# A change to a kernel

A Trainium2 kernel in raw Bass for eight cores. Each change is traced through the code before it is run; then its result is given, and at the end why.

## The inputs

From the reference program:

~~~python
D_MODEL = 1024
BATCH = 8
SEQ = 4096
DEPTH = 2
N_EVEN = (DEPTH + 1) // 2
N_ODD = DEPTH // 2
RMS_EPS = 1e-5
LN_EPS = 1e-5
D_FF = 4 * D_MODEL
GM_WIDTH = D_MODEL
GM_GROUPS = 8
GM_CH = GM_WIDTH // GM_GROUPS
GM_CHUNK = 128
SSM_D_INNER = D_MODEL
SSM_HEADDIM = 64
SSM_HEADS = SSM_D_INNER // SSM_HEADDIM
SSM_GROUPS = 4
SSM_STATE = 128
SSM_CONV = 4
SSD_CHUNK = 128
SSM_CONV_DIM = SSM_D_INNER + 2 * SSM_GROUPS * SSM_STATE
IN_EVEN = 2 * GM_WIDTH + SSM_D_INNER + SSM_CONV_DIM + SSM_HEADS
MIX_EVEN = GM_WIDTH + SSM_D_INNER
ATTN_HEADS = 16
ATTN_KV_HEADS = 2
ATTN_HEAD_DIM = 64
ATTN_WINDOW = 128
ATTN_BLOCK = ATTN_WINDOW
QKV_DIM = (ATTN_HEADS + 2 * ATTN_KV_HEADS) * ATTN_HEAD_DIM
kernel_name = "hybrid_gmlp_ssd_swa_sinks"
def setup_inputs(seed: int = 0) -> dict:
    key = jax.random.key(seed)
    ks = jax.random.split(key, 24)
    nrm = jax.random.normal
    f32 = jnp.float32
    dt0 = jnp.exp(jax.random.uniform(ks[10], (N_EVEN, SSM_HEADS), f32, np.log(1e-3), np.log(1e-1)))
    return {
        "x": nrm(ks[0], (BATCH, SEQ, D_MODEL), f32),
        "norm_mix_g": 1.0 + 0.02 * nrm(ks[1], (DEPTH, D_MODEL), f32),
        "norm_mlp_g": 1.0 + 0.02 * nrm(ks[2], (DEPTH, D_MODEL), f32),
        "final_norm_g": 1.0 + 0.02 * nrm(ks[3], (D_MODEL,), f32),
        "w_in_even": nrm(ks[4], (N_EVEN, D_MODEL, IN_EVEN), f32) * D_MODEL ** -0.5,
        "w_out_even": nrm(ks[5], (N_EVEN, MIX_EVEN, D_MODEL), f32) * MIX_EVEN ** -0.5,
        "gm_ln_g": 1.0 + 0.02 * nrm(ks[6], (N_EVEN, GM_WIDTH), f32),
        "gm_ln_b": 0.02 * nrm(ks[7], (N_EVEN, GM_WIDTH), f32),
        "gm_w_s": nrm(ks[8], (N_EVEN, GM_GROUPS, GM_CHUNK, GM_CHUNK), f32) * 0.5 * GM_CHUNK ** -0.5,
        "gm_b_s": 1.0 + 0.02 * nrm(ks[9], (N_EVEN, GM_GROUPS, GM_CHUNK), f32),
        "ssm_conv_w": nrm(ks[11], (N_EVEN, SSM_CONV, SSM_CONV_DIM), f32) * SSM_CONV ** -0.5,
        "ssm_conv_b": 0.02 * nrm(ks[12], (N_EVEN, SSM_CONV_DIM), f32),
        "ssm_dt_bias": dt0 + jnp.log(-jnp.expm1(-dt0)),
        "ssm_a_log": jnp.log(jax.random.uniform(ks[13], (N_EVEN, SSM_HEADS), f32, 1.0, 16.0)),
        "ssm_d": 1.0 + 0.1 * nrm(ks[14], (N_EVEN, SSM_HEADS), f32),
        "ssm_norm_g": 1.0 + 0.02 * nrm(ks[15], (N_EVEN, SSM_D_INNER), f32),
        "w_qkv": nrm(ks[16], (N_ODD, D_MODEL, QKV_DIM), f32) * D_MODEL ** -0.5,
        "b_qkv": 0.02 * nrm(ks[17], (N_ODD, QKV_DIM), f32),
        "w_o": nrm(ks[18], (N_ODD, ATTN_HEADS * ATTN_HEAD_DIM, D_MODEL), f32) * (ATTN_HEADS * ATTN_HEAD_DIM) ** -0.5,
        "b_o": 0.02 * nrm(ks[19], (N_ODD, D_MODEL), f32),
        "attn_sinks": 0.5 * nrm(ks[20], (N_ODD, ATTN_HEADS), f32),
        "w_up": nrm(ks[21], (DEPTH, D_MODEL, D_FF), f32) * D_MODEL ** -0.5,
        "w_down": nrm(ks[22], (DEPTH, D_FF, D_MODEL), f32) * D_FF ** -0.5,
    }
~~~

## The kernel

This version passes the check below. Parts that the changes do not touch are left out, as marked.

~~~python
import numpy as np
from contextlib import ExitStack
import concourse.bass as bass
import concourse.mybir as mybir
from concourse.bass_utils import run_bass_kernel_spmd
F32 = mybir.dt.float32
BF16 = mybir.dt.bfloat16
AF = mybir.ActivationFunctionType
ALU = mybir.AluOpType
AX = mybir.AxisListType
PP_GMIX0, PP_GMLP0, PP_GMIX1, PP_GMLP1 = 0, 8, 16, 24
PP_CONVW, PP_CONVB, PP_BQ, PP_BK, PP_NG, PP_LNG, PP_LNB = 32, 96, 112, 120, 121, 129, 137
NPP = 145
BC_GF, BC_BO, BC_BV, BC_DTB, BC_ALOG, BC_DSK, BC_SINK = 0, 1024, 2048, 2176, 2192, 2208, 2224
NBC = 2240
# ... lines 16 to 19 left out
NWM, NWD = 4, 2
# ... lines 21 to 24 left out
    def at(self, t, k=0):
        return self.sem, (t * self.per + k + 1) * self.unit
    def inc(self, t, k=0):
        assert self.given == t * self.per + k, (self.given, t, k)
        self.given += 1
        return self.sem, self.unit
# ... lines 31 to 41 left out
def plan():
    pts = []
    def add(name, side=0, first=(), last=()):
        pts.append([name, list(first), list(last), side])
    for oc in range(16):
        add("cv%d" % oc, 1 if oc >= 4 and oc not in (5, 8) else 0, [oc // 4] if oc % 4 == 0 else [], [oc // 4] if oc % 4 == 3 else [])
    for i in range(8):
        add("z%d" % i, 0, [M_Z + i // 4] if i % 4 == 0 else [], [M_Z + i // 4] if i % 4 == 3 else [])
    for i in range(8):
        add("u%d" % i, 0, [M_U + i // 4] if i % 4 == 0 else [], [M_U + i // 4] if i % 4 == 3 else [])
    for i in range(8):
        add("v%d" % i, 2 if i == 7 else 0, [M_V + i] if i < 2 else [], [M_V + i - 6] if i >= 6 else [])
    for g in range(8):
        add("gm%d" % g, 1 if g in (2, 5) else 0)
    for s in range(1, 5):
        for g in range(4):
            add("s%d%d" % (s, g), 0 if (s, g) in ((1, 0), (4, 3)) else 1)
    for tc in range(4):
        add("wo%d" % tc, 0, range(M_WOUT, M_WOUT + 4) if tc == 0 else [], range(M_WOUT, M_WOUT + 4) if tc == 3 else [])
    add("ab", 4)
# ... lines 62 to 68 stand in the diff
    for n in range(34):
        add("at%d" % n, 1 if n < 32 and n % 4 else 0)
    for i in range(5):
        add("tl%d" % i, 1 if i < 4 else 0, [M_WO, M_WO + 1] if i == 0 else [], [M_WO, M_WO + 1] if i == 3 else [])
# ... lines 73 to 97 left out
def build(NT=8):
    nc = bass.Bass("TRN2", target_bir_lowering=False)
    st = ExitStack()
    nidx = norm_order(NT)
# ... lines 102 to 105 left out
    def sig(name, per, unit=1):
        return Sig(nc, st, name, per, unit)
    x_d = dram("x", [4096, 1024], F32, "ExternalInput")
    out_d = dram("out", [4096, 1024], F32, "ExternalOutput")
    w_in_d = dram("w_in", [1024, 5136], F32, "ExternalInput")
# ... lines 111 to 116 left out
    bc_d = dram("bc", [1, NBC], F32, "ExternalInput")
# ... lines 118 to 132 left out
    blk_m = [cut(w_in_d[:, c:c + 512]) for c in (3072, 3584, 4096, 4608, 2048, 2560, 0, 512, 1024, 1536)]
# ... lines 134 to 154 left out
    gains = sb("gains", [128, 40], F32)
    bc = sb("bc_sb", [128, 1, NBC], F32)
    ident_bf = sb("ident_bf", [128, 128], BF16)
    triu_f = sb("triu_f", [128, 128], F32)
# ... lines 159 to 162 left out
    gmWT = sb("gmWT", [128, 8, 128], BF16)
    gmR = sb("gmR", [128, 8, 128], F32)
    wdt = sb("wdt", [128, 8, 16], BF16)
    identD = sb("identD", [128, 16, 128], BF16)
# ... lines 167 to 174 left out
    vtok = sb("vtok", [128, 5, 128], BF16)
# ... lines 176 to 182 left out
    junk = sb("junk", [128, 1024], BF16)
    K = 1024
    SCR_BYTES = 60 * K
    scr = sb("scr", [128, SCR_BYTES // 2], BF16)
    def sview(off, shape, dt):
        n = 1
        for s in shape:
            n *= s
        nb = n * (4 if dt == F32 else 2)
        assert off % 4 == 0 and off + nb <= SCR_BYTES, (off, nb)
        v = scr[:, off // 2:(off + nb) // 2]
        if dt == F32:
            v = v.bitcast(F32)
        if len(shape) == 2:
            return v.rearrange("p (a b) -> p a b", b=shape[1])
        if len(shape) == 3:
            return v.rearrange("p (a b c) -> p a b c", b=shape[1], c=shape[2])
        return v
    guT = sview(0, [8, 512], BF16)
    xcT = sview(8 * K, [16, 512], BF16)
    wT = [sview(8 * K + i * 4 * K, [16, 128], BF16) for i in range(2)]
    xtok = sview(24 * K, [4, 1024], BF16)
    mixB = sview(24 * K, [4, 8, 128], BF16)
    Btok = sview(32 * K, [4, 512], BF16)
    sz = sview(36 * K, [4, 1024], BF16)
    vn = sview(44 * K, [4, 1024], BF16)
    t1 = [sview(44 * K + i * 4 * K, [1024], F32) for i in range(2)]
    gv = sview(52 * K, [2, 1024], F32)
    Eb = [yTm[:, 4 + 2 * i:6 + 2 * i, :].rearrange("p a b -> p (a b)").bitcast(F32) for i in range(2)]
    aR = sview(56 * K, [512], F32)
    acc = [sview(52 * K + i * 2 * K, [512], F32) for i in range(4)]
    xw = [yTm[:, 2 * i:2 * i + 2, :].rearrange("p a b -> p (a b)") for i in range(2)]
    qT = sview(0, [8, 512], BF16)
    aoT = sview(8 * K, [4, 8, 128], BF16)
    Pb = [sview(16 * K + i * K, [2, 256], BF16) for i in range(2)]
    PT = [sview(18 * K + i * K, [4, 128], BF16) for i in range(2)]
    attn = [sview(20 * K + i * 2 * K, [1024], BF16) for i in range(2)]
# ... lines 220 to 229 stand in the diff
    def bank16(b):
        return pairs[b // 2][:].bitcast(BF16)[:, (b % 2) * 1024:(b % 2 + 1) * 1024]
    def ppc(c):
        return pp[:, c:c + 1]
    def bcv(c, n):
        return bc[:, 0, c:c + n]
    def hs(a):
# ... lines 237 to 243 stand in the diff
    d_cast = [sig("d_cast%d" % i, 1, 16) for i in range(NWD)]
    d_fill = [sig("d_fill%d" % i, 1, 16) for i in range(NWD)]
    d_kept = [sig("d_kept%d" % i, 1, 16) for i in range(NWD)]
    x_in = [sig("x_in%d" % i, 2, 16) for i in range(2)]
    h_in = sig("h_in", 1, 16)
    o_out = [sig("o_out%d" % i, 1, 16) for i in range(4)]
    set_pool = sig("set_pool", 1)
    set_dve = sig("set_dve", 1)
    set_act = sig("set_act", 1)
    gm_tr = sig("gm_tr", 1)
    gm_wt = sig("gm_wt", 1)
    gm_rs = sig("gm_rs", 1)
    gm_r = sig("gm_r", 1)
# ... lines 257 to 263 left out
    v_nyt = sig("v_nyt", 1)
# ... lines 265 to 337 left out
    def view_m(t, b):
        return ring_m[(t * NBM + b) % NWM][:, 0:8 * cols_m[b]].rearrange("p (k c) -> p k c", c=cols_m[b])
    def view_d(t, b):
        return ring_d[(t * NBD + b) % NWD][:].rearrange("p (k c) -> p k c", c=512)
    def ready_m(t, b):
# ... lines 343 to 345 left out
        if t == 0:
            return m_cast[i % NWM].at(i // NWM)
        return m_fill[i % NWM].at(i // NWM - len(range(i % NWM, NBM, NWM)))
# ... lines 349 to 376 left out
    def hidden_free(t, u, L):
        q, r = divmod(u, 16)
# ... lines 379 to 397 stand in the diff
                sp.dma_start(out=out_d[t * 512 + c * 128:t * 512 + (c + 1) * 128, :], in_=h[t % 2][:, c, :]).then_inc(*o_out[c].inc(t))
        def keep_m(b):
            sp.wait_ge(*ready_m(0, b))
            n = 8 * cols_m[b]
            sp.dma_start(out=wscr_m[b, :, 0:n], in_=ring_m[b % NWM][:, 0:n]).then_inc(*m_kept[b % NWM].inc(b // NWM))
        def keep_d(b):
            sp.wait_ge(*ready_d(0, b))
            sp.dma_start(out=wscr_d[b], in_=ring_d[b % NWD][:]).then_inc(*d_kept[b % NWD].inc(b // NWD))
        def refill_m(t, b):
            i = t * NBM + b + NWM
            t2, b2 = divmod(i, NBM)
            if 0 < t2 < NT:
                sp.wait_ge(*m_kept[b2 % NWM].at(b2 // NWM))
                if t == 0:
                    sp.wait_ge(*m_kept[b % NWM].at(b // NWM))
                sp.wait_ge(*used_m(t, b))
                n = 8 * cols_m[b2]
                sp.dma_start(out=ring_m[i % NWM][:, 0:n], in_=wscr_m[b2, :, 0:n]).then_inc(*m_fill[i % NWM].inc(i // NWM - len(range(i % NWM, NBM, NWM))))
        def refill_d(t, b):
            i = t * NBD + b + NWD
            t2, b2 = divmod(i, NBD)
            if 0 < t2 < NT:
                sp.wait_ge(*d_kept[b2 % NWD].at(b2 // NWD))
                if t == 0:
                    sp.wait_ge(*d_kept[b % NWD].at(b // NWD))
                sp.wait_ge(*used_d(t, b))
                sp.dma_start(out=ring_d[i % NWD][:], in_=wscr_d[b2]).then_inc(*d_fill[i % NWD].inc(i // NWD - len(range(i % NWD, NBD, NWD))))
        def side(t, u):
            b = mlp_unit(u)[1]
            if t == 0 and NT > 1 and u == mlp_first_unit(b):
# ... lines 428 to 438 stand in the diff
                    for b in FIRST[name]:
                        keep_m(b)
                for b in LAST[name]:
                    refill_m(t, b)
                if t:
# ... lines 444 to 450 stand in the diff
                        load_x(t + 1, 1 + int(name[2:]) // 8)
                if name == "tl4":
                    if t:
                        store_out(t - 1)
                    if t + 1 < NT:
                        load_h(t + 1)
        for u in range(64):
            side(NT - 1, u)
        store_out(NT - 1)
# ... lines 460 to 467 stand in the diff
        pool.memset(mhalf[:], -0.5)
        pool.memset(sel[:], 0.0)
        pool.memset(dtA3[:], 0.0)
        pool.memset(maskf, 0.0).then_inc(*set_pool.inc(0))
        pool.wait_ge(*set_pool.at(0))
        pool.affine_select(out=ident_f, in_=ident_f, pattern=[[-1, 128]], compare_op=ALU.is_equal, fill=0.0, base=0, channel_multiplier=1)
        pool.affine_select(out=triu_f[:], in_=triu_f[:], pattern=[[1, 128]], compare_op=ALU.is_ge, fill=0.0, base=0, channel_multiplier=-1)
        pool.affine_select(out=mnegf, in_=mnegf, pattern=[[1, 128]], compare_op=ALU.is_ge, fill=NEG, base=0, channel_multiplier=-1)
# ... lines 476 to 482 stand in the diff
        pool.memset(maskb0[:, 0:128], NEG)
        pool.memset(prevT[:], 0.0)
        pool.memset(prev_bf[:], 0.0)
# ... lines 486 to 493 stand in the diff
                pool.wait_ge(*m_kept[b % NWM].at(b // NWM - 1))
            pool.dma_start(out=view_m(0, b), in_=blk_m[b]).then_inc(*m_cast[b % NWM].inc(b // NWM))
# ... lines 496 to 501 left out
        def pt(t, name):
            if t == 0:
                for b in LAST[name]:
                    if b + NWM < NBM:
                        cast_m(b + NWM)
                if name == "tl0":
                    for b in range(NWD):
                        cast_d(b)
            if t:
                for u in SIDE[name]:
                    side(t - 1, u)
                if name == "tl4":
                    final(t - 1, 3)
# ... lines 515 to 520 left out
        def rsqrt(out, in_, n, eps):
            pool.tensor_scalar(out=in_, in0=in_, scalar1=eps, scalar2=None, op0=ALU.add).then_inc(*g_eps.inc(g_eps.given))
            pool.wait_ge(*g_eps.at(g_eps.given - 1))
            return pool.tensor_tensor(out=out, in0=in_, in1=mhalf[:, 0:n], op=ALU.pow)
        def norm_r(q, t, c):
            i = nidx[q, t, c]
            pool.wait_ge(*a_nsq.at(i))
            rsqrt(nrs[:, i % 4:i % 4 + 1], nss[:, i % 4:i % 4 + 1], 1, 1024.0 * EPS).then_inc(*g_nrs.inc(i))
# ... lines 529 to 534 left out
        for c in range(4):
            norm_r("a", 0, c)
        for t in range(NT):
            for name in NAMES:
                if name[0] == "v" and int(name[1]) % 2:
                    tc = int(name[1]) // 2
                    pool.wait_ge(*v_mv.at(t, tc))
# ... lines 542 to 549 stand in the diff
                    pool.wait_ge(*a_u.at(t, g))
                    pool.tensor_tensor(out=guT[:, g, :], in0=acc[g % 2], in1=guT[:, g, :], op=ALU.mult).then_inc(*g_gm.inc(t, g))
                elif name[0] == "s":
                    tc, g = int(name[1]) - 1, int(name[2])
                    if g == 0:
# ... lines 555 to 560 left out
                        pool.tensor_tensor(out=hs(xw[tc % 2]), in0=hs(xtok[:, tc, :]), in1=bc16(dts[:, 9, tc * 16:(tc + 1) * 16]), op=ALU.mult).then_inc(*g_xw.inc(t, tc))
                    if g == 1:
# ... lines 563 to 567 left out
                        pool.tensor_tensor(out=hs(prevT[:]), in0=hs(prevT[:]), in1=bc16(dts[:, 8, tc * 16:(tc + 1) * 16]), op=ALU.mult).then_inc(*g_pm.inc(t, tc))
                    if g == 3:
                        pool.wait_ge(*v_pa.at(t, tc))
                        pool.wait_ge(*p_z.at(t, tc))
# ... lines 572 to 579 stand in the diff
                elif name[:2] == "at" and int(name[2:]) % 8 == 4:
                    if t + 1 < NT:
                        norm_r("a", t + 1, int(name[2:]) // 8)
                elif name[:2] == "tl" and name != "tl0":
                    norm_r("d", t, int(name[2]) - 1)
                if name == "tl0":
                    pool.wait_ge(*p_pv.at(t, 31))
                    pool.tensor_copy(out=kT[:, 0:128], in_=kT[:, 512:640]).then_inc(*g_kv.inc(t, 0))
                    pool.tensor_copy(out=vtok[:, 0, :], in_=vtok[:, 4, :]).then_inc(*g_kv.inc(t, 1))
                pt(t, name)
        for u in range(64):
            side(NT - 1, u)
# ... lines 592 to 603 stand in the diff
            if free:
                pe.wait_ge(*free)
            if i >= 2:
                pe.wait_ge(*v_nyt.at(i - 2))
            for j in range(8):
                m = pe.transpose(out=bank16(3 if q == "a" else 4 + i % 2)[:, j * 128:(j + 1) * 128], in_=ys[i % 2][:, j * 128:(j + 1) * 128], identity=ident_bf[:])
            m.then_inc(*p_nt.inc(i))
        def unit(t, u, L):
            q, blk, what = mlp_unit(u)
            r = u % 16
            if L:
# ... lines 615 to 617 left out
                elif t:
                    pe.wait_ge(*added(t - 1, 62 + u, 1))
                elif u == 0:
                    pe.wait_ge(*gm_r.at(7))
            else:
                w, ready, bk = view_m(t, M_MLP + blk), ready_m(t, M_MLP + blk), bank(u % 4)
# ... lines 624 to 627 left out
            if u == 0:
                pe.wait_ge(*v_nyt.at(nidx["d" if L else "b", t, 3]))
# ... lines 630 to 637 left out
        def pt(t, name):
            if t:
# ... lines 640 to 646 stand in the diff
                if oc % 4 == 0:
                    pe.wait_ge(*ready_m(t, M_XBC + oc // 4))
                if oc == 0:
                    pe.wait_ge(*v_nyt.at(nidx["a", t, 3]))
# ... lines 651 to 653 left out
                elif t:
                    pe.wait_ge(*v_wp.at(t - 1, 4 + oc))
# ... lines 656 to 666 stand in the diff
                    m.then_inc(*p_dt.inc(t))
                if t and oc == 1:
                    norm_t("d", t - 1, 3)
                pt(t, "cv%d" % oc)
            for i in range(8):
                n, tc = divmod(i, 4)
                w = view_m(t, M_Z + n)
# ... lines 674 to 685 left out
                if i < 4:
# ... lines 687 to 690 left out
                    for j in range(8):
                        m = pe.transpose(out=bank16(4 + i % 2)[:, j * 128:(j + 1) * 128], in_=xcT[:, j, cs], identity=ident_bf[:])
                    m.then_inc(*p_xt.inc(t, i))
                elif i < 6:
                    pe.wait_ge(*a_xc.at(t, 11))
                    pe.wait_ge(*a_xt.at(t, i - 2))
                    for c in range(2):
                        cs = slice((2 * (i - 4) + c) * 128, (2 * (i - 4) + c + 1) * 128)
# ... lines 699 to 704 stand in the diff
                if i % 4 == 0:
                    pe.wait_ge(*ready_m(t, M_U + i // 4))
# ... lines 707 to 710 left out
                if i == 4:
                    pe.wait_ge(*v_dt.at(t, 5))
                    pe.wait_ge(*a_bt.at(t, 1))
                    for tc in range(4):
                        pe.matmul(bank(4)[:, tc * 16:(tc + 1) * 16], lhsT=triu_f[:], rhs=dtA3[:, tc, 0:16], start=True, stop=True)
                    for tc in range(4):
                        m = pe.matmul(bank(4)[:, 64 + tc * 16:64 + (tc + 1) * 16], lhsT=triu_f[:, 127:128].to_broadcast([128, 128]), rhs=dtA3[:, tc, 0:16], start=True, stop=True)
                    m.then_inc(*p_ac.inc(t, 0))
                    for tc in range(4):
                        m = pe.matmul(bank(5)[0:96, tc * 128:(tc + 1) * 128], lhsT=dtA3[:, tc, :], rhs=triu_f[:], start=True, stop=True)
                    m.then_inc(*p_ac.inc(t, 1))
                pt(t, "u%d" % i)
            for i in range(8):
                tc, n = divmod(i, 2)
                w = view_m(t, M_V + n)
# ... lines 726 to 807 left out
            for tc in range(4):
                for n in range(2):
# ... lines 810 to 816 left out
                    elif i == 2:
                        pe.wait_ge(*v_t.at(t, 10))
                    elif i >= 3:
                        pe.wait_ge(*v_wo.at(t, i - 3))
                    pe.wait_ge(*v_mb.at(t, tc))
                    for k in range(16):
                        w = view_m(t, M_WOUT + 2 * n + k // 8)
# ... lines 824 to 828 left out
                if tc:
                    norm_t("b", t, tc - 1, free=v_pa.at(t, 3))
                pt(t, "wo%d" % tc)
            pt(t, "ab")
# ... lines 833 to 842 stand in the diff
                if i % 4 == 0:
                    pe.wait_ge(*ready_m(t, M_QKV + i // 4))
                if i == 0:
                    pe.wait_ge(*v_nyt.at(nidx["c", t, 3]))
# ... lines 847 to 851 left out
            w = view_m(t, M_QKV + 2)
# ... lines 853 to 863 left out
            def heads_t(tc):
                pe.wait_ge(*v_at.at(t, tc))
                pe.wait_ge(*v_pt.at(t, 8 * tc + 9 if tc < 3 else 31))
                for j in range(8):
                    m = pe.transpose(out=bank16(3)[:, j * 128:(j + 1) * 128], in_=attn[tc % 2][:, j * 128:(j + 1) * 128], identity=ident_bf[:])
# ... lines 869 to 871 left out
            for n in range(34):
                if n < 32:
                    tc, hd, e = heads(n)
# ... lines 875 to 883 left out
                if n >= 2:
                    i = n - 2
                    tc, hd, e = heads(i)
                    pe.wait_ge(*v_pt.at(t, i))
                    if i % 8 == 0:
                        pe.wait_ge(*(v_at.at(t, tc - 1) if tc else v_nyt.at(nidx["c", t, 3])))
# ... lines 890 to 893 left out
                if 0 <= n - 1 < 32:
# ... lines 895 to 902 left out
                    if i % 8 == 7 and t + 1 < NT:
                        pe.wait_ge(*v_nyt.at(nidx["a", t + 1, i // 8]))
                    for e in range(2):
                        for hf in range(2):
                            m = pe.transpose(out=bank16(2 + i % 2)[:, (2 * e + hf) * 128:(2 * e + hf + 1) * 128], in_=Pb[i % 2][:, e, hf * 128:(hf + 1) * 128], identity=ident_bf[:])
# ... lines 908 to 910 left out
                if n % 8 == 7 and t + 1 < NT:
                    norm_t("a", t + 1, n // 8, free=v_pt.at(t, n - 2))
                pt(t, "at%d" % n)
            for i in range(5):
                if i < 4:
                    for n in range(2):
                        if i == 0:
                            pe.wait_ge(*ready_m(t, M_WO + n))
                        w = view_m(t, M_WO + n)
# ... lines 920 to 923 left out
                        elif x < 4:
# ... lines 925 to 932 left out
                if i >= 2:
                    norm_t("d", t, i - 2, free=v_at.at(t, 3))
                pt(t, "tl%d" % i)
        norm_t("d", NT - 1, 3)
        for u in range(64):
            unit(NT - 1, u, 1)
    def scalar_program(act):
        act.wait_ge(*c_in[1].at(0))
        act.activation(out=aneg[:], in_=bcv(BC_ALOG, 16), func=AF.Exp).then_inc(*set_act.inc(0))
# ... lines 942 to 949 stand in the diff
            if i >= 2:
                act.wait_ge(*p_nt.at(i - 2))
            act.activation(out=ys[i % 2][:], in_=src, func=AF.Square, accum_out=nss[:, i % 4:i % 4 + 1]).then_inc(*a_nsq.inc(i))
        def unit(t, u, L):
# ... lines 954 to 963 left out
            elif L and q == 3 and what[2] == 1:
# ... lines 965 to 968 left out
                act.activation(out=junk[:], in_=h[t % 2][:, tc, :], func=AF.Square, accum_out=fst[:, tc, 0:1]).then_inc(*a_fs.inc(t, tc))
        late = []
        def pt(t, name):
            if t:
                for u in late + SIDE[name][:-1]:
                    unit(t - 1, u, 1)
# ... lines 975 to 983 stand in the diff
                if oc >= 4:
                    act.wait_ge(*a_xc.at(t, oc - 4))
                act.activation(out=acc[oc % 4], in_=bank(oc % 4), func=AF.Identity, bias=ppc(PP_CONVB + oc), scale=ppc(PP_CONVW + 48 + oc)).then_inc(*a_cv.inc(t, oc))
# ... lines 987 to 998 left out
            for i in range(8):
# ... lines 1000 to 1005 left out
                elif i < 6:
                    act.wait_ge(*p_bt.at(t, i - 4))
                    act.activation(out=Btok[:, 2 * (i - 4):2 * (i - 4) + 2, :], in_=bank16(4 + i % 2).rearrange("p (c n) -> p c n", n=512), func=AF.Copy).then_inc(*a_bt.inc(t, i - 4))
# ... lines 1009 to 1014 stand in the diff
                    act.activation(out=dts[:, 3, :], in_=dts[:, 2, :], func=AF.Ln, bias=1.0).then_inc(*a_dt.inc(t, 1))
# ... lines 1016 to 1077 left out
            for u in range(64):
                unit(t, u, 0)
# ... lines 1080 to 1087 stand in the diff
                pt(t, "q%d" % i)
            act.wait_ge(*p_q.at(t, 8))
            if t:
                act.wait_ge(*g_kv.at(t - 1, 0))
            act.activation(out=kT[:, 128:640], in_=bank(0), func=AF.Identity, bias=ppc(PP_BK)).then_inc(*a_q.inc(t, 8))
            pt(t, "kv")
            for n in range(34):
                if n < 32:
                    tc, hd, _ = heads(n)
# ... lines 1097 to 1100 left out
                    for i in range(2):
                        act.activation(out=Pb[n % 2][:, i, :], in_=bank(n % 2)[:, i * 256:(i + 1) * 256], func=AF.Exp, bias=sl[:, 1, hd + i:hd + i + 1], scale=0.125, accum_out=sl[:, 2, hd + i:hd + i + 1]).then_inc(*a_p.inc(t, 2 * n + i))
# ... lines 1103 to 1120 left out
        for u in late + list(range(64)):
            unit(NT - 1, u, 1)
# ... lines 1123 to 1154 stand in the diff
            i = nidx[q, t, c]
            dve.wait_ge(*p_nt.at(i))
            yT = yTd if q == "d" else yTm
            dve.tensor_copy(out=yT[:, :, c * 128:(c + 1) * 128], in_=bank16(3 if q == "a" else 4 + i % 2).rearrange("p (j t) -> p j t", t=128)).then_inc(*v_nyt.inc(i))
        def scale(w, base, s):
            for k in range(8):
                v = dve.tensor_scalar(out=w[:, k, :], in0=w[:, k, :], scalar1=gains[:, base + k:base + k + 1], scalar2=None, op0=ALU.mult)
            v.then_inc(*s)
        def scale_m(b):
            dve.wait_ge(*m_cast[b % NWM].at(b // NWM))
            scale(view_m(0, b), gain_m[b], m_scaled.inc(SCALE_M.index(b)))
# ... lines 1166 to 1168 left out
        def final(t, tc):
            dve.wait_ge(*g_fr.at(t, tc))
            dve.scalar_tensor_tensor(out=h[t % 2][:, tc, :], in0=h[t % 2][:, tc, :], scalar=fst[:, tc, 1:2], in1=bcv(BC_GF, 1024), op0=ALU.mult, op1=ALU.mult).then_inc(*v_fo.inc(t, tc))
        def unit(t, u, L):
# ... lines 1173 to 1184 left out
            else:
# ... lines 1186 to 1188 left out
                dve.tensor_tensor(out=hv, in0=bk, in1=hv, op=ALU.add).then_inc(*v_mu[L].inc(t, 8 * q + r - 8 if L else u))
# ... lines 1190 to 1192 left out
        def pt(t, name):
            if t == 0:
                for b in SCALE_AT.get(name, ()):
                    scale_m(b)
            if t == 1 and name == "cv0":
                scale_d(0)
            if t:
                for u in late + SIDE[name][:-1]:
                    unit(t - 1, u, 1)
                late[:] = SIDE[name][-1:]
                if name == "tl4":
                    final(t - 1, 3)
        for c in range(4):
            norm_y("a", 0, c)
            if c:
                norm_e("a", 0, c - 1)
        norm_e("a", 0, 3)
        pt(0, "start")
        for t in range(NT):
            for oc in range(16):
# ... lines 1213 to 1216 left out
                dve.tensor_tensor(out=a_[:, 0:3], in0=a_[:, 0:3], in1=corr[:, oc, :], op=ALU.add).then_inc(*v_cv.inc(t, 4 * oc))
                dve.tensor_copy(out=tails[:, oc, :], in_=bk[:, 509:512]).then_inc(*v_tl.inc(t, oc))
# ... lines 1219 to 1228 stand in the diff
                    norm_e("d", t - 1, 3)
                pt(t, "cv%d" % oc)
            for i in range(8):
                def tap(k, n):
                    return pp[:, PP_CONVW + 16 * k:PP_CONVW + 16 * (k + 1)].unsqueeze(2).to_broadcast([128, 16, n])
                if i == 0:
                    dve.wait_ge(*v_tl.at(t, 15))
                    dve.wait_ge(*v_cv.at(t, 60))
                    dve.tensor_tensor(out=corr[:], in0=tails[:], in1=tap(0, 3), op=ALU.mult).then_inc(*v_co.inc(t, 0))
                    dve.tensor_tensor(out=corr1[:, :, 0:2], in0=tails[:, :, 1:3], in1=tap(1, 2), op=ALU.mult).then_inc(*v_co.inc(t, 1))
                if i == 1:
                    dve.wait_ge(*v_co.at(t, 1))
                    dve.tensor_tensor(out=corr[:, :, 0:2], in0=corr[:, :, 0:2], in1=corr1[:, :, 0:2], op=ALU.add).then_inc(*v_co.inc(t, 2))
                    dve.tensor_tensor(out=corr1[:, :, 2:3], in0=tails[:, :, 2:3], in1=tap(2, 1), op=ALU.mult).then_inc(*v_co.inc(t, 3))
# ... lines 1243 to 1248 stand in the diff
                    dve.wait_ge(*a_dt.at(t, 1))
                    dve.scalar_tensor_tensor(out=dts[:, 4, :], in0=dts[:, 0, :], scalar=0.0, in1=dts[:, 3, :], op0=ALU.max, op1=ALU.add).then_inc(*v_dt.inc(t, 2))
                    dve.wait_ge(*v_dt.at(t, 2))
                    for r in range(3):
                        dve.tensor_tensor(out=dtA3[:, :, 32 * r:32 * r + 16], in0=dts[:, 4, :].rearrange("p (c h) -> p c h", h=16), in1=aneg[:].unsqueeze(1).to_broadcast([128, 4, 16]), op=ALU.mult).then_inc(*v_dt.inc(t, 3 + r))
# ... lines 1254 to 1272 left out
            def layernorm(tc):
                s = lnst[:, tc % 2, :]
                dve.wait_ge(*g_ri.at(t, tc))
                dve.tensor_scalar(out=vn[:, tc, :], in0=gv[:, tc % 2, :], scalar1=s[:, 12:13], scalar2=s[:, 14:15], op0=ALU.subtract, op1=ALU.mult).then_inc(*v_ln.inc(t, tc))
# ... lines 1277 to 1288 left out
            def weights(tc, g):
# ... lines 1290 to 1293 left out
                dve.tensor_tensor(out=wT[tc % 2][:, 4 * g:4 * g + 4, :], in0=Eb[g % 2].rearrange("p (h l) -> p h l", l=128), in1=bank(0)[:, g * 128:(g + 1) * 128].unsqueeze(1).to_broadcast([128, 4, 128]), op=ALU.mult).then_inc(*v_wt.inc(t, 4 * tc + g))
# ... lines 1295 to 1297 left out
            for g in range(8):
# ... lines 1299 to 1301 left out
                dve.scalar_tensor_tensor(out=acc[g % 2].rearrange("p (c t) -> p c t", t=128), in0=bank(4 + g % 2).rearrange("p (c t) -> p c t", t=128), scalar=ppc(PP_LNG + g), in1=gmR[:, g, :].unsqueeze(1).to_broadcast([128, 4, 128]), op0=ALU.mult, op1=ALU.add).then_inc(*v_gm.inc(t, g))
                if g == 0:
                    dve.wait_ge(*a_dt.at(t, 3))
                    dve.tensor_tensor(out=dts[:, 9, :], in0=dts[:, 9, :], in1=dts[:, 4, :], op=ALU.mult).then_inc(*v_dt.inc(t, 7))
# ... lines 1306 to 1308 left out
            for s in range(1, 5):
                tc = s - 1
                y_ = t1[tc % 2]
                for g in range(4):
                    if s < 4:
                        weights(s, g)
                    if g == 1:
# ... lines 1316 to 1319 left out
                        dve.tensor_tensor(out=hs(y_), in0=hs(pairs[2][:]), in1=bc16(dts[:, 7, tc * 16:(tc + 1) * 16]), op=ALU.mult).then_inc(*v_t.inc(t, 3 * tc))
                    if g == 2:
                        dve.wait_ge(*v_t.at(t, 3 * tc))
                        dve.wait_ge(*p_y.at(t, tc))
                        dve.tensor_tensor(out=y_, in0=pairs[1][:], in1=y_, op=ALU.add).then_inc(*v_t.inc(t, 3 * tc + 1))
                        dve.wait_ge(*v_t.at(t, 3 * tc + 1))
                        dve.tensor_tensor(out=y_, in0=y_, in1=sz[:, tc, :], op=ALU.mult).then_inc(*v_t.inc(t, 3 * tc + 2))
                    if g == 3:
                        dve.wait_ge(*p_s.at(t, tc))
                        dve.wait_ge(*g_pm.at(t, tc))
                        dve.tensor_tensor(out=prevT[:], in0=pairs[2][:], in1=prevT[:], op=ALU.add).then_inc(*v_pa.inc(t, tc))
# ... lines 1331 to 1337 stand in the diff
                for n in range(2):
                    dve.wait_ge(*p_wo.at(t, 2 * tc + n))
                    hv = h[t % 2][:, tc, n * 512:(n + 1) * 512]
                    dve.tensor_tensor(out=hv, in0=bank((0, 1, 3)[(2 * tc + n) % 3]), in1=hv, op=ALU.add).then_inc(*v_wo.inc(t, 2 * tc + n))
                    if tc == 1 and n == 1:
                        mixed(3)
                if tc:
                    norm_e("b", t, tc - 1)
                pt(t, "wo%d" % tc)
            norm_y("b", t, 3)
            pt(t, "ab")
# ... lines 1349 to 1363 stand in the diff
            dve.wait_ge(*p_q.at(t, 9))
            if t:
                dve.wait_ge(*g_kv.at(t - 1, 1))
            dve.tensor_tensor(out=vtok[:, 1:5, :], in0=bank(1).rearrange("p (c d) -> p c d", d=128), in1=bcv(BC_BV, 128).unsqueeze(1).to_broadcast([128, 4, 128]), op=ALU.add).then_inc(*v_v.inc(t))
            pt(t, "kv")
            for n in range(34):
                if n < 32:
                    tc, hd, _ = heads(n)
                    sl = ast[:, tc % 2]
                    dve.wait_ge(*p_sc.at(t, n))
                    dve.tensor_reduce(out=sl[:, 0, hd:hd + 2], in_=bank(n % 2).rearrange("p (e s) -> p e s", s=256), axis=AX.X, op=ALU.max).then_inc(*v_mx.inc(t, n))
                    dve.wait_ge(*v_mx.at(t, n))
                    dve.scalar_tensor_tensor(out=sl[:, 1, hd:hd + 2], in0=sl[:, 0, hd:hd + 2], scalar=-0.125, in1=negsink[:, hd:hd + 2], op0=ALU.mult, op1=ALU.min).then_inc(*v_nm.inc(t, n))
                if n >= 8 and n % 8 == 0:
                    tc = n // 8 - 1
                    dve.wait_ge(*v_nm.at(t, n - 1))
                    dve.tensor_tensor(out=ast[:, tc % 2, 3, :], in0=bcv(BC_SINK, 16), in1=ast[:, tc % 2, 1, :], op=ALU.add).then_inc(*v_sk.inc(t, tc))
# ... lines 1381 to 1386 left out
                if n >= 9 and n % 8 == 1:
# ... lines 1388 to 1391 left out
                    dve.tensor_tensor(out=sl[:, 5, :], in0=sl[:, 4, :], in1=sl[:, 2, :], op=ALU.add).then_inc(*v_sm.inc(t, tc))
# ... lines 1393 to 1398 left out
                    dve.tensor_tensor(out=hs(attn[tc % 2]), in0=hs(pairs[2][:]), in1=bc16(sl[:, 5, :]), op=ALU.mult).then_inc(*v_at.inc(t, tc))
# ... lines 1400 to 1404 left out
            for i in range(5):
                if i < 4:
                    for n in range(2):
# ... lines 1408 to 1411 left out
                        dve.tensor_tensor(out=hv, in0=bank((2 * i + n) % 4), in1=hv, op=ALU.add).then_inc(*v_wp.inc(t, 2 * i + n))
# ... lines 1413 to 1431 left out
def _host_inputs(inp):
# ... lines 1433 to 1445 left out
    bc = np.concatenate([
# ... lines 1447 to 1468 left out
~~~

## The check

Each version is built for the chip and then run in the instruction-level simulator with its race detector on. The run must end, and the outputs must be finite and agree with the reference within bounds. A version can fail by a data race, a semaphore race, a deadlock, NaN or inf, wrong values, a read of memory that it has not written, or a refusal by the build. The simulator fills memory that was never written with NaN and refuses most reads of bytes that still belong to an earlier tile.

## Change 1, to the kernel above

~~~diff
--- before.py
+++ after.py
@@ -62,7 +62,8 @@
     for u in range(64):
         b = mlp_unit(u)[1]
         add("b%d" % u, 0, [M_MLP + b] if u == mlp_first_unit(b) else [], [M_MLP + b] if u == mlp_last_unit(b) else [])
-    add("bc", 4)
+    add("bc", 2)
+    add("bd", 2)
     for i in range(8):
         add("q%d" % i, 0, [M_QKV + i // 4] if i % 4 == 0 else [], [M_QKV + i // 4] if i % 4 == 3 else [])
     add("kv", 0, [M_QKV + 2], [M_QKV + 2])
@@ -220,10 +221,10 @@
     xs = [sview(44 * K + i * 4 * K, [1024], F32) for i in range(2)]
     gmw_ld = sview(0, [8, 128], F32)
     bs_f = sview(4 * K, [1024], F32)
-    wdt_f = sview(8 * K, [8, 16], F32)
-    maskf = sview(9 * K, [256], F32)
-    ident_f = sview(10 * K, [128], F32)
-    mnegf = sview(11 * K, [128], F32)
+    wdt_f = sview(44 * K, [8, 16], F32)
+    maskf = sview(45 * K, [256], F32)
+    ident_f = sview(46 * K, [128], F32)
+    mnegf = sview(47 * K, [128], F32)
     pairs = [st.enter_context(nc.psum_tensor("ps%d" % i, [128, 1024], F32)) for i in range(4)]
     def bank(b):
         return pairs[b // 2][:, (b % 2) * 512:(b % 2 + 1) * 512]
@@ -237,7 +238,8 @@
         return a.rearrange("p (h d) -> p h d", d=64)
     def bc16(a):
         return a.unsqueeze(2).to_broadcast([128, 16, 64])
-    c_in = [sig("c_in%d" % i, 1, 16) for i in range(5)]
+    c_in = [sig("c_in%d" % i, 1, 16) for i in range(6)]
+    x0_in = [sig("x0_in%d" % i, 1, 16) for i in range(4)]
     m_cast = [sig("m_cast%d" % i, 1, 16) for i in range(NWM)]
     m_fill = [sig("m_fill%d" % i, 1, 16) for i in range(NWM)]
     m_kept = [sig("m_kept%d" % i, 1, 16) for i in range(NWM)]
@@ -379,19 +381,22 @@
         return a_hid[L].at(t, 8 * q + r) if r < 8 else added(t, u, L)
     def sync_program(sp):
         sp.dma_start(out=pp[:], in_=pp_d[:, :]).then_inc(*c_in[0].inc(0))
-        sp.dma_start(out=bc[:], in_=bc_d.partition_broadcast(128)).then_inc(*c_in[1].inc(0))
+        sp.dma_start(out=bc[:, :, BC_BV:], in_=bc_d[:, BC_BV:].partition_broadcast(128)).then_inc(*c_in[1].inc(0))
+        for c in range(4):
+            sp.dma_start(out=h[0][:, c, :], in_=x_d[c * 128:(c + 1) * 128, :]).then_inc(*x0_in[c].inc(0))
+        sp.dma_start(out=wdt_f, in_=w_in_d[:, 5120:5136].rearrange("(kc p) c -> p kc c", p=128)).then_inc(*c_in[4].inc(0))
         sp.dma_start(out=gmw_ld, in_=gmw_d.rearrange("g t s -> t g s")).then_inc(*c_in[2].inc(0))
         sp.dma_start(out=bs_f.unsqueeze(1), in_=gmb_d.partition_broadcast(128)).then_inc(*c_in[3].inc(0))
-        sp.dma_start(out=wdt_f, in_=w_in_d[:, 5120:5136].rearrange("(kc p) c -> p kc c", p=128)).then_inc(*c_in[4].inc(0))
+        sp.dma_start(out=bc[:, :, 0:BC_BV], in_=bc_d[:, 0:BC_BV].partition_broadcast(128)).then_inc(*c_in[5].inc(0))
         def load_x(t, c):
             if c >= 2:
                 sp.wait_ge(*v_ny.at(nidx["a", t, c - 2]))
-            sp.dma_start(out=xs[c % 2], in_=x_d[t * 512 + c * 128:t * 512 + (c + 1) * 128, :]).then_inc(*x_in[c % 2].inc(t, c // 2))
+            sp.dma_start(out=xs[c % 2], in_=x_d[t * 512 + c * 128:t * 512 + (c + 1) * 128, :]).then_inc(*x_in[c % 2].inc(t - 1, c // 2))
         def load_h(t):
             if t >= 2:
                 for c in range(4):
                     sp.wait_ge(*o_out[c].at(t - 2))
-            sp.dma_start(out=h[t % 2][:], in_=x_d[t * 512:(t + 1) * 512, :].rearrange("(c p) d -> p c d", p=128)).then_inc(*h_in.inc(t))
+            sp.dma_start(out=h[t % 2][:], in_=x_d[t * 512:(t + 1) * 512, :].rearrange("(c p) d -> p c d", p=128)).then_inc(*h_in.inc(t - 1))
         def store_out(t):
             for c in range(4):
                 sp.wait_ge(*v_fo.at(t, c))
@@ -428,11 +433,6 @@
                 keep_d(b)
             if u == mlp_last_unit(b):
                 refill_d(t, b)
-        load_x(0, 0)
-        load_x(0, 1)
-        load_h(0)
-        load_x(0, 2)
-        load_x(0, 3)
         for t in range(NT):
             for name in NAMES:
                 if t == 0 and NT > 1:
@@ -444,7 +444,7 @@
                     for u in SIDE[name]:
                         side(t - 1, u)
                 if t + 1 < NT:
-                    if name == "bc":
+                    if name == "bd":
                         load_x(t + 1, 0)
                         load_x(t + 1, 1)
                     if name in ("at8", "at16"):
@@ -460,8 +460,7 @@
         for c in range(4):
             sp.wait_ge(*o_out[c].at(NT - 1))
     def pool_program(pool):
-        for b in range(NWM):
-            pool.dma_start(out=view_m(0, b), in_=blk_m[b]).then_inc(*m_cast[b].inc(0))
+        pool.dma_start(out=view_m(0, 0), in_=blk_m[0]).then_inc(*m_cast[0].inc(0))
         pool.memset(ident_f, 1.0)
         pool.memset(triu_f[:], 1.0)
         pool.memset(mnegf, 0.0)
@@ -476,7 +475,9 @@
         pool.affine_select(out=maskf[:, 0:128], in_=maskf[:, 0:128], pattern=[[1, 128]], compare_op=ALU.is_ge, fill=NEG, base=-1, channel_multiplier=-1)
         pool.affine_select(out=maskf[:, 128:256], in_=maskf[:, 128:256], pattern=[[-1, 128]], compare_op=ALU.is_ge, fill=NEG, base=0, channel_multiplier=1).then_inc(*set_pool.inc(1))
         pool.wait_ge(*set_pool.at(1))
-        pool.tensor_copy(out=ident_bf[:], in_=ident_f)
+        pool.tensor_copy(out=ident_bf[:], in_=ident_f).then_inc(*set_pool.inc(2))
+        for b in range(1, NWM):
+            pool.dma_start(out=view_m(0, b), in_=blk_m[b]).then_inc(*m_cast[b].inc(0))
         pool.tensor_copy(out=mneg[:], in_=mnegf)
         pool.tensor_copy(out=maskb[:], in_=maskf)
         pool.tensor_copy(out=maskb0[:, 128:256], in_=maskf[:, 128:256])
@@ -486,8 +487,7 @@
         pool.memset(corr[:], 0.0)
         pool.memset(junk[:, 0:128], 1.0)
         pool.memset(kT[:], 0.0)
-        pool.memset(vtok[:], 0.0).then_inc(*set_pool.inc(2))
-        pool.wait_ge(*set_pool.at(2))
+        pool.memset(vtok[:], 0.0).then_inc(*set_pool.inc(3))
         def cast_m(b):
             pool.wait_ge(*used_m(0, b - NWM))
             if NT > 1:
@@ -542,8 +542,8 @@
                     rsqrt(lnst[:, tc % 2, 14:15], lnst[:, tc % 2, 13:14], 1, EPS).then_inc(*g_ri.inc(t, tc))
                 elif name in ("wo1", "wo2", "wo3", "ab"):
                     norm_r("b", t, 3 if name == "ab" else int(name[2]) - 1)
-                elif name in ("b59", "b61", "b63"):
-                    norm_r("c", t, (int(name[1:]) - 59) // 2)
+                elif name in ("b60", "b62", "b63"):
+                    norm_r("c", t, int(name[1:]) // 2 - 30 if name != "b63" else 2)
                 elif name[0] == "g":
                     g = int(name[2:])
                     pool.wait_ge(*v_gm.at(t, g))
@@ -572,8 +572,10 @@
                         pool.tensor_copy(out=prev_bf[:], in_=prevT[:]).then_inc(*g_pb.inc(t, tc))
                 elif name == "wo0":
                     groups_r(t, 3)
-                elif name == "bc":
+                elif name == "bd":
                     norm_r("c", t, 3)
+                    if t == 0:
+                        pool.wait_ge(*c_in[5].at(0))
                     for c in range(4):
                         pool.wait_ge(*v_ny.at(nidx["c", t, c]))
                         pool.tensor_tensor(out=h[t % 2][:, c, :], in0=h[t % 2][:, c, :], in1=bcv(BC_BO, 1024), op=ALU.add).then_inc(*g_bo.inc(t, c))
@@ -592,12 +594,6 @@
         final(NT - 1, 3)
     def tensor_program(pe):
         pe.wait_ge(*set_pool.at(2))
-        pe.wait_ge(*c_in[2].at(0))
-        for g in range(8):
-            pe.transpose(out=bank(g)[:, 0:128], in_=gmw_ld[:, g, :], identity=ident_f).then_inc(*gm_tr.inc(g))
-        for g in range(8):
-            pe.wait_ge(*gm_wt.at(g))
-            pe.matmul(bank(g)[:, 0:128], lhsT=junk[:, 0:128], rhs=gmWT[:, g, :], start=True, stop=True).then_inc(*gm_rs.inc(g))
         def norm_t(q, t, c, free=None):
             i = nidx[q, t, c]
             pe.wait_ge(*v_ny.at(i))
@@ -640,7 +636,7 @@
                 for u in SIDE[name]:
                     unit(t - 1, u, 1)
         for c in range(4):
-            norm_t("a", 0, c, free=v_nyt.at(c - 1) if c else gm_r.at(7))
+            norm_t("a", 0, c, free=v_nyt.at(c - 1) if c else None)
         for t in range(NT):
             for oc in range(16):
                 w = view_m(t, M_XBC + oc // 4)
@@ -656,11 +652,12 @@
                 for k in range(8):
                     m = pe.matmul(bank(oc % 4), lhsT=w[:, k, (oc % 4) * 128:(oc % 4 + 1) * 128], rhs=yTm[:, k, :], start=k == 0, stop=k == 7)
                 m.then_inc(*p_in.inc(t, oc))
-                if oc == 4:
+                if oc == 10:
                     if t:
                         pe.wait_ge(*v_nyt.at(nidx["d", t - 1, 3]))
                     else:
                         pe.wait_ge(*set_dve.at(1))
+                        pe.wait_ge(*v_nyt.at(nidx["a", 0, 3]))
                     for tc in range(4):
                         for k in range(8):
                             m = pe.matmul(bank(5)[:, tc * 16:(tc + 1) * 16], lhsT=yTm[:, k, tc * 128:(tc + 1) * 128], rhs=wdt[:, k, :], start=k == 0, stop=k == 7)
@@ -699,6 +696,15 @@
                         for g in range(4):
                             m = pe.transpose(out=bank16(4 + i % 2)[:, (4 * c + g) * 128:(4 * c + g + 1) * 128], in_=xcT[:, 8 + g, cs], identity=ident_bf[:])
                     m.then_inc(*p_bt.inc(t, i - 4))
+                if t == 0 and i == 2:
+                    pe.wait_ge(*c_in[2].at(0))
+                    for g in range(8):
+                        pe.transpose(out=bank(6 + g // 4)[:, (g % 4) * 128:(g % 4 + 1) * 128], in_=gmw_ld[:, g, :], identity=ident_f).then_inc(*gm_tr.inc(g))
+                if t == 0 and i == 5:
+                    pe.wait_ge(*gm_wt.at(7))
+                    pe.wait_ge(*set_pool.at(3))
+                    for g in range(8):
+                        pe.matmul(bank(6 + g // 4)[:, (g % 4) * 128:(g % 4 + 1) * 128], lhsT=junk[:, 0:128], rhs=gmWT[:, g, :], start=True, stop=True).then_inc(*gm_rs.inc(g))
                 pt(t, "z%d" % i)
             for i in range(8):
                 w = view_m(t, M_U + i // 4)
@@ -833,10 +839,12 @@
             norm_t("b", t, 3)
             for u in range(64):
                 unit(t, u, 0)
-                if u in (59, 61, 63):
-                    norm_t("c", t, (u - 59) // 2)
+                if u in (61, 63):
+                    norm_t("c", t, (u - 61) // 2)
                 pt(t, "b%d" % u)
             pt(t, "bc")
+            norm_t("c", t, 2)
+            pt(t, "bd")
             norm_t("c", t, 3)
             for i in range(8):
                 w = view_m(t, M_QKV + i // 4)
@@ -942,8 +950,8 @@
         def norm_sq(q, t, c):
             i = nidx[q, t, c]
             if q == "a":
-                act.wait_ge(*x_in[c % 2].at(t, c // 2))
-                src = xs[c % 2]
+                act.wait_ge(*(x_in[c % 2].at(t - 1, c // 2) if t else x0_in[c].at(0)))
+                src = xs[c % 2] if t else h[0][:, c, :]
             else:
                 act.wait_ge(*(v_wo.at(t, 2 * c + 1) if q == "b" else v_mu[0].at(t, 57 + 2 * c) if q == "c" else v_wp.at(t, 2 * c + 1)))
                 src = h[t % 2][:, c, :]
@@ -975,9 +983,7 @@
                 late[:] = SIDE[name][-1:]
         for c in range(4):
             norm_sq("a", 0, c)
-        act.wait_ge(*set_pool.at(2))
-        act.wait_ge(*set_dve.at(1))
-        act.wait_ge(*gm_r.at(7))
+        act.wait_ge(*set_dve.at(0))
         for t in range(NT):
             def conv_in(oc):
                 act.wait_ge(*p_in.at(t, oc))
@@ -1009,6 +1015,8 @@
                 pt(t, "z%d" % i)
             for i in range(8):
                 if i == 0:
+                    if t == 0:
+                        act.wait_ge(*gm_r.at(7))
                     act.wait_ge(*v_dt.at(t, 1))
                     act.activation(out=dts[:, 2, :], in_=dts[:, 1, :], func=AF.Exp, scale=-1.0).then_inc(*a_dt.inc(t, 0))
                     act.wait_ge(*a_dt.at(t, 0))
@@ -1080,8 +1088,9 @@
                 if u in (59, 61, 63):
                     norm_sq("c", t, (u - 59) // 2)
                 pt(t, "b%d" % u)
+            pt(t, "bc")
             norm_sq("c", t, 3)
-            pt(t, "bc")
+            pt(t, "bd")
             for i in range(8):
                 act.wait_ge(*p_q.at(t, i))
                 act.activation(out=qT[:, i, :], in_=bank(i % 4), func=AF.Identity, bias=ppc(PP_BQ + i)).then_inc(*a_q.inc(t, i))
@@ -1123,32 +1132,20 @@
     def vector_program(dve):
         dve.wait_ge(*c_in[0].at(0))
         dve.wait_ge(*c_in[1].at(0))
-        dve.wait_ge(*c_in[4].at(0))
         dve.wait_ge(*set_act.at(0))
         dve.tensor_scalar(out=gains[:, 0:32], in0=pp[:, 0:32], scalar1=32.0, scalar2=None, op0=ALU.mult)
         dve.tensor_scalar(out=gains[:, 32:40], in0=pp[:, PP_NG:PP_NG + 8], scalar1=16.0, scalar2=None, op0=ALU.mult)
-        dve.tensor_scalar(out=bcv(BC_GF, 1024), in0=bcv(BC_GF, 1024), scalar1=32.0, scalar2=None, op0=ALU.mult)
         dve.tensor_scalar(out=negsink[:], in0=bcv(BC_SINK, 16), scalar1=-1.0, scalar2=None, op0=ALU.mult)
         dve.tensor_scalar(out=aneg[:], in0=aneg[:], scalar1=-1.0, scalar2=None, op0=ALU.mult).then_inc(*set_dve.inc(0))
         dve.wait_ge(*set_dve.at(0))
         dve.wait_ge(*set_pool.at(2))
         for i in range(3):
             dve.tensor_copy(out=sel[32 * i:32 * i + 16, :], in_=ident_f[32 * i:32 * i + 16, 32 * i:32 * i + 16])
-        for k in range(8):
-            dve.tensor_scalar(out=wdt[:, k, :], in0=wdt_f[:, k, :], scalar1=gains[:, k:k + 1], scalar2=None, op0=ALU.mult)
         for hd in range(16):
-            v = dve.tensor_scalar(out=identD[:, hd, :], in0=ident_f, scalar1=bcv(BC_DSK + hd, 1), scalar2=None, op0=ALU.mult)
-        v.then_inc(*set_dve.inc(1))
-        for g in range(8):
-            dve.wait_ge(*gm_tr.at(g))
-            dve.tensor_tensor(out=gmWT[:, g, :], in0=bank(g)[:, 0:128], in1=triu_f[:], op=ALU.mult).then_inc(*gm_wt.inc(g))
-        dve.wait_ge(*c_in[3].at(0))
-        for g in range(8):
-            dve.wait_ge(*gm_rs.at(g))
-            dve.scalar_tensor_tensor(out=gmR[:, g, :], in0=bank(g)[:, 0:128], scalar=ppc(PP_LNB + g), in1=bs_f[:, g * 128:(g + 1) * 128], op0=ALU.mult, op1=ALU.add).then_inc(*gm_r.inc(g))
+            dve.tensor_scalar(out=identD[:, hd, :], in0=ident_f, scalar1=bcv(BC_DSK + hd, 1), scalar2=None, op0=ALU.mult)
         def norm_y(q, t, c):
             i = nidx[q, t, c]
-            src = xs[c % 2] if q == "a" else h[t % 2][:, c, :]
+            src = xs[c % 2] if q == "a" and t else h[t % 2][:, c, :]
             dve.wait_ge(*g_nrs.at(i))
             dve.tensor_scalar(out=ys[i % 2][:], in0=src, scalar1=nrs[:, i % 4:i % 4 + 1], scalar2=None, op0=ALU.mult).then_inc(*v_ny.inc(i))
         def norm_e(q, t, c):
@@ -1219,10 +1216,15 @@
                 for i in range(1, 4):
                     dve.wait_ge(*v_cv.at(t, 4 * oc + i - 1))
                     dve.scalar_tensor_tensor(out=a_[:, i:512], in0=bk[:, 0:512 - i], scalar=ppc(PP_CONVW + (3 - i) * 16 + oc), in1=a_[:, i:512], op0=ALU.mult, op1=ALU.add).then_inc(*v_cv.inc(t, 4 * oc + i))
-                if oc == 6:
+                if t == 0 and oc == 8:
+                    dve.wait_ge(*c_in[4].at(0))
+                    for k in range(8):
+                        v = dve.tensor_scalar(out=wdt[:, k, :], in0=wdt_f[:, k, :], scalar1=gains[:, k:k + 1], scalar2=None, op0=ALU.mult)
+                    v.then_inc(*set_dve.inc(1))
+                if oc == 12:
                     dve.wait_ge(*p_dt.at(t))
                     dve.tensor_tensor(out=dts[:, 0, :].rearrange("p (c h) -> p c h", h=16), in0=bank(5)[:, 0:64].rearrange("p (c h) -> p c h", h=16), in1=bcv(BC_DTB, 16).unsqueeze(1).to_broadcast([128, 4, 16]), op=ALU.add).then_inc(*v_dt.inc(t, 0))
-                if oc == 7:
+                if oc == 13:
                     dve.wait_ge(*v_dt.at(t, 0))
                     dve.scalar_tensor_tensor(out=dts[:, 1, :], in0=dts[:, 0, :], scalar=-1.0, in1=dts[:, 0, :], op0=ALU.mult, op1=ALU.max).then_inc(*v_dt.inc(t, 1))
                 if t and oc == 0:
@@ -1243,6 +1245,17 @@
                 if i == 2:
                     dve.wait_ge(*v_co.at(t, 3))
                     dve.tensor_tensor(out=corr[:, :, 0:1], in0=corr[:, :, 0:1], in1=corr1[:, :, 2:3], op=ALU.add).then_inc(*v_co.inc(t, 4))
+                if t == 0 and i == 3:
+                    for g in range(8):
+                        dve.wait_ge(*gm_tr.at(g | 3))
+                        dve.tensor_tensor(out=gmWT[:, g, :], in0=bank(6 + g // 4)[:, (g % 4) * 128:(g % 4 + 1) * 128], in1=triu_f[:], op=ALU.mult).then_inc(*gm_wt.inc(g))
+                if t == 0 and i == 6:
+                    dve.wait_ge(*c_in[3].at(0))
+                    for g in range(8):
+                        dve.wait_ge(*gm_rs.at(g | 3))
+                        dve.scalar_tensor_tensor(out=gmR[:, g, :], in0=bank(6 + g // 4)[:, (g % 4) * 128:(g % 4 + 1) * 128], scalar=ppc(PP_LNB + g), in1=bs_f[:, g * 128:(g + 1) * 128], op0=ALU.mult, op1=ALU.add).then_inc(*gm_r.inc(g))
+                    dve.wait_ge(*c_in[5].at(0))
+                    dve.tensor_scalar(out=bcv(BC_GF, 1024), in0=bcv(BC_GF, 1024), scalar1=32.0, scalar2=None, op0=ALU.mult)
                 pt(t, "z%d" % i)
             for i in range(8):
                 if i == 0:
@@ -1331,7 +1344,8 @@
                         if tc:
                             mixed(tc - 1)
                     pt(t, "s%d%d" % (s, g))
-            dve.wait_ge(*h_in.at(t))
+            if t:
+                dve.wait_ge(*h_in.at(t - 1))
             for tc in range(4):
                 if tc:
                     norm_y("b", t, tc - 1)
@@ -1349,15 +1363,17 @@
             norm_e("b", t, 3)
             for u in range(64):
                 unit(t, u, 0)
-                if u in (59, 61, 63):
-                    c = (u - 59) // 2
-                    norm_y("c", t, c)
-                    if c:
-                        norm_e("c", t, c - 1)
+                if u in (60, 62):
+                    norm_y("c", t, u // 2 - 30)
+                if u == 62:
+                    norm_e("c", t, 0)
                 pt(t, "b%d" % u)
+            norm_y("c", t, 2)
+            norm_e("c", t, 1)
+            pt(t, "bc")
+            norm_y("c", t, 3)
             norm_e("c", t, 2)
-            norm_y("c", t, 3)
-            pt(t, "bc")
+            pt(t, "bd")
             norm_e("c", t, 3)
             for i in range(8):
                 pt(t, "q%d" % i)
~~~

### Trace

1. The hunks in order.
- `plan`: `bc` with 4 side units becomes `bc` 2 and `bd` 2.
- Scratch: `wdt_f`, `maskf`, `ident_f`, `mnegf` move from 8..12K to 44..48K.
- Signals: `c_in` has 6 entries; `x0_in` is new.
- Sync: `bc` loads in two parts, tile 0 goes straight to `h[0]`, `x_in` and `h_in` count from t-1, and `load_x(t+1, 0/1)` moves to `bd`.
- Pool: casts 1..3 are issued later; `set_pool.inc(2)` sits on the `ident_bf` copy and `inc(3)` on the `vtok` memset; one wait is dropped; the "c" norms move; a `c_in[5]` wait is added.
- PE: the gm setup moves to z2/z5 in banks 6 and 7; dt moves from cv4 to cv10 in bank 5; "c" transposes move.
- Act: tile 0 source, shorter start wait, `gm_r` wait at u0, `norm_sq("c", t, 3)` after `bc`.
- DVE: `wdt` at cv8, dt reads at cv12/13, gm at z3/z6, GF scaling at z6, "c" norms moved.

2. Side units: cv 10, v7 2, gm 2, s 14, ab 4, bc+bd 4, at 24, tl 4 make 64. PE, Act and DVE each call `pt` for `bd`; Pool and sync walk `NAMES`. Nothing is lost.

3. Does scratch 44..48K collide? `wdt_f` is 512 B at 44K, `maskf` 1 KiB at 45K, `ident_f` 512 B at 46K, `mnegf` 512 B at 47K. Other tenants are `vn`, `t1[0]` and `xs[0]`; `sz` ends at 44K and `acc` starts at 52K. Tile 0 no longer uses `xs`. The first later writer is `layernorm` on DVE in the v phase. By then DVE has waited `gm_tr.at(7)` at z3, which covers the PE reads of `ident_f`. Pool's copies of `maskf` and `mnegf` precede its `g_nrs` increments, which DVE waited for. `wdt_f` is read by DVE itself at cv8, and DVE's waits from cv9 on for `v_cv` increments of its later work cover that read. `xs[0]` is rewritten at `bd`. Closed.

4. `gmw_ld` (0..4K) now lives until z2 and `bs_f` (4..8K) until z6. The next tenant is `guT` at 0..8K. Act takes `act.wait_ge(*gm_r.at(7))` before anything of u0, and `gm_r` 8 follows every read of both. `xcT` from 8K, `xtok`, `Btok` and `sz` do not reach below 8K. Closed.

5. What did `set_pool.at(2)` cover that it no longer covers? `mneg`, masks, `prevT`, `prev_bf`, `corr`, `junk`, `kT`, `vtok`.
- `corr` is read by DVE at cv0 of tile 0. Before that, `norm_y("a", 0, 3)` waits `g_nrs.at(3)`, incremented by a Pool op issued after all memsets. The Trainium skill (GPSIMD reference) says each core finishes its share of N before starting N+1 and an instruction completes when all eight cores are done, so that increment implies the memsets landed.
- `junk` is read by PE at z5 behind `set_pool.at(3)`. The printed Act write of `junk` is in an L unit, from tile 1 on; Act lines 987 to 1005 are left out.
- The same-page warning about a Pool op reading another core's partitions concerns the dropped wait. Pool's first reads afterwards are `nss` and `mhalf`. `mhalf` was memset before `set_pool.inc(0)`, which was waited for. Pool's reads of `prevT` come after waits on DVE, which itself waited for `g_nrs`.
- `triu_f`, `sel`, `dtA3`, `ident_f` precede `inc(1)`; `ident_bf` carries `inc(2)`, which PE and DVE wait for.

6. `set_dve.inc(1)` now follows `wdt` at cv8. `identD` and `sel` are earlier on DVE, whose queue is in order, and PE takes `set_dve.at(1)` at cv10 before the s phase. Act's start wait `set_dve.at(0)` implies `c_in[0]`, so `pp` is loaded. Does cv10 lock? DVE reaches cv8 with PE's product 8, which PE issued before cv10. DVE's `p_dt` wait is at cv12, after PE's cv10. No cycle.

7. Bank 5. PE writes at cv10 after `v_nyt` of d(t-1,3) or a(0,3). DVE reads at cv12. The next printed PE write to bank 5 is the transpose at z1. Is the cv12 read over? Lines 674 to 690, with the z bank and its waits, are left out. The printed order has the z1 products before the transposes. A z product that follows bank rotation into cv13's bank needs DVE's cv13 reads, which come after `v_dt.inc(t, 0)` at cv12. The exact wait is unseen, so this stays a small residue and not a finding. u0 waits `v_dt.at(t, 1)`, made at cv13.

8. Gm in banks 6 and 7. PE at z2 writes g 0..3 into bank 6 and 4..7 into bank 7. DVE waits `gm_tr.at(g | 3)`: value 4 for g 0..3, 8 for g 4..7, so no bank is read while PE still writes it. PE at z5 waits `gm_wt.at(7)` = 8 before rewriting; DVE at z6 waits `gm_rs.at(g | 3)` the same way. Each group is one start=True matmul on its own 128 columns (512 B, four to a 2 KiB bank). `first_mm` clears bits, not data, by the Trainium skill's PSUM page, and nothing accumulates. Printed t=0 work uses banks 0 to 5; the L unit takes `gm_r.at(7)` at its first use. Cycle? DVE z3 needs PE z2; PE z5 needs DVE z3; DVE z6 needs PE z5; Act u0 needs DVE z6. Acyclic.

9. Tile 0 input. Act waits `x0_in[c]` and reads `h[0][:, c, :]`; DVE reads it after `g_nrs`, which follows Act. DVE's add at wo0 without `h_in` has all four loads behind it through `g_nrs` 0..3. `h_in.inc(t - 1)` starts at given 0 for t=1; `x_in.inc(t - 1, c // 2)` gives 0, 0, one per parity, then 1 for c 2 and 3, matching `per` 2. `at` uses t-1 as well.

10. Split of `bc`. 2048..2240 holds BV, DTB, ALOG, DSK, SINK, behind `c_in[1]`; shapes are [128,1,192]. BO is read by Pool after `c_in[5]`; GF is scaled by DVE after `c_in[5]` and first read in `final` from tile 1. The ranges are disjoint.

11. The "c" chain.
- c0: Act u59 (`v_mu` 57), Pool b60 (60//2-30=0), DVE u60, PE after u61, `norm_e` at DVE u62.
- c1: Act u61, Pool b62, DVE u62, PE after u63, `norm_e` after the loop.
- c2: Act u63 needs `p_nt` c0, met after u61; Pool b63; DVE after the loop; PE between `bc` and `bd`.
- c3: Act after `bc` needs `p_nt` c1; Pool `bd`; DVE after `bc`; PE after `bd`.

The index order c0..c3 is kept. `norm_e` c0 writes `yTm` after PE's u61, past the up products of q 3 (u 48..55).

12. Do side units block that chain? For t of 1 or more `bc` has units 32, 33 and `bd` 34, 35. Act runs 32 at `bc`, 33 and 34 at `bd`. If PE's unit 35 needs unit 33 drained, Act reaches 33 after `norm_sq` c3, which needs `p_nt` c1 and `v_mu` 63, both before PE's `bc`. PE's c2 transpose needs DVE's `norm_y` c2, placed before DVE's `bc`. DVE's `norm_e` c2 follows `norm_y` c3, which needs only Pool's `bd` and Act. No printed wait closes a cycle. `g_bo` waits all four `v_ny`, and `norm_r` c3 has seen Act's reads.

13. No printed line yields a failure. The riskiest new access is `gmw_ld`/`bs_f` living under `guT`, closed by Act's `gm_r.at(7)`; next is DVE's read of bank 5 at cv12, whose closing wait at z1 is partly unseen. The forecast is a pass, with a data race at bank 5 as the main alternative.

Verdict before the run: it passes the check (chance of passing: 86 in 100).

### Result

The version passed the check. It also gave the right result on a Trainium2 chip.

## Why change 1 passed

A near version failed with a data race:

~~~text
PsumBankConflict: PSUM bank conflict (core 0): DVE READ(ps3) and the earlier PE WRITE(ps3) both use PSUM bank 6, partitions 0-31, and nothing orders them: the earlier instruction is PE instruction #244 and engine DVE is only synchronized with PE instructions through #241.
Prior Instruction I-343 :  PE Matmult out=[dt.float32@ps3_set+384:[[1024, 128], [1, 128]]] in=[dt.float32@scr_set+11776:[[15360, 128], [1, 128]], dt.float32@scr_set+384:[[15360, 128], [1, 128]]] start_tensor_calc=True stop_tensor_calc=True is_transpose=True tile_size=(128, 128) tile_position=(0, 0)  update:S[gm_tr]++1
[cut]
~~~

From that version to this one:

~~~diff
--- before.py
+++ after.py
@@ -1248,10 +1248,10 @@
                 if t == 0 and i == 3:
                     for g in range(8):
-                        dve.wait_ge(*gm_tr.at(g))
+                        dve.wait_ge(*gm_tr.at(g | 3))
                         dve.tensor_tensor(out=gmWT[:, g, :], in0=bank(6 + g // 4)[:, (g % 4) * 128:(g % 4 + 1) * 128], in1=triu_f[:], op=ALU.mult).then_inc(*gm_wt.inc(g))
                 if t == 0 and i == 6:
                     dve.wait_ge(*c_in[3].at(0))
                     for g in range(8):
-                        dve.wait_ge(*gm_rs.at(g))
+                        dve.wait_ge(*gm_rs.at(g | 3))
                         dve.scalar_tensor_tensor(out=gmR[:, g, :], in0=bank(6 + g // 4)[:, (g % 4) * 128:(g % 4 + 1) * 128], scalar=ppc(PP_LNB + g), in1=bs_f[:, g * 128:(g + 1) * 128], op0=ALU.mult, op1=ALU.add).then_inc(*gm_r.inc(g))
                     dve.wait_ge(*c_in[5].at(0))
~~~

The easiest place to break was the shared PSUM banks of the gm setup. Four groups g now occupy each of banks 6 and 7, 128 fp32 columns each, so DVE's read of group 0 shares a bank with PE's writes of groups 1 to 3. Disjoint columns do not help.

The near version waited `gm_tr.at(g)`: at g = 0 that is value 1, one finished transpose. The message's PE write has output `ps3_set+384`, columns 384 to 511 of bank 6, and input `scr_set+384`, so it is g = 3, PE instruction #244. DVE was synchronized only through #241, the g = 0 transpose.

`gm_tr.at(g | 3)` waits for value 4 for g = 0..3 and 8 for g = 4..7, so a bank's four writes finish before its first read. `gm_rs.at(g | 3)` does the same for the row sums; that half of the near version's fault is likely, since its message names only the transpose. In the other direction `pe.wait_ge(*gm_wt.at(7))` keeps PE's second round behind all DVE reads.

The deciding rule is in the message and in the Trainium skill's PSUM page: two engines must be ordered per bank and quadrant, not per address. That page measures such collisions as a hardware error with wrong data; the near version on a chip is not run.

The trace in hindsight. The forecast was right. Step 8 decided it: `gm_tr.at(g | 3)` gives value 4 for g 0..3 and 8 for g 4..7, and it names the shared bank as the reason.

Step 12 is right in "Act runs 32 at `bc`": unit 31, left over from `ab`, already runs at `b0`, because every `pt` call runs `late` and then sets it anew, also for a name without side units.

Step 7 left bank 5 at z1 open on left-out lines; the passes show no conflict found there, though the closing line stays unseen. Step 8's bank use at tile 0, step 5's `junk` writers and step 11's q 3 range also rest partly on left-out lines. Step 13 ranked `gmw_ld` under `guT` as riskiest; the near run failed at the bank wait instead.

To carry over. When outputs that each had a PSUM bank are packed several to a bank, check that another engine's first read waits for the last write into that bank, and that rewrites wait for the last read, rather than for the matching slice alone.
